# A change to a kernel

A Trainium2 kernel in raw Bass. Each change is traced through the code before it is run; then its result is given, and at the end why.

## The inputs

From the reference program:

~~~python
D_MODEL = 1024
BATCH = 1
SEQ = 256
DEPTH = 1
HEAD_DIM = 64
N_HEADS_MIX = 8
BRANCH_WIDTH = N_HEADS_MIX * HEAD_DIM
N_BRANCHES = 3
IDX_HEADS = 16
IDX_DIM = 64
TOPK_MAX = 256
Q_BLOCK = 128
D_FF = 4 * D_MODEL
LN_EPS = 1e-5
DEEPNORM_ALPHA = (2.0 * DEPTH) ** 0.25
DEEPNORM_BETA = (8.0 * DEPTH) ** -0.25
FORGET_BIAS_MEAN = 3.0
IN_SIZES = (
    BRANCH_WIDTH, BRANCH_WIDTH, BRANCH_WIDTH,
    IDX_HEADS * IDX_DIM, IDX_DIM, IDX_HEADS,
    BRANCH_WIDTH, BRANCH_WIDTH, BRANCH_WIDTH,
    N_HEADS_MIX,
    BRANCH_WIDTH, BRANCH_WIDTH, BRANCH_WIDTH,
    N_BRANCHES * D_MODEL,
)
V_SECTIONS = (2, 8, 12)
IN_COLS = sum(IN_SIZES)
CHUNK = 64
EPS = 1e-6
HG_HEADS = 8
HG_DK = 128
HG_DV = D_MODEL // HG_HEADS
HG_WIDTH_K = HG_HEADS * HG_DK
HG_WIDTH_V = HG_HEADS * HG_DV
GDN_QK_HEADS = 8
GDN_V_HEADS = 16
GDN_DK = 128
GDN_DV = 128
GDN_WIDTH_K = GDN_QK_HEADS * GDN_DK
GDN_WIDTH_V = GDN_V_HEADS * GDN_DV
CONV_K = 4
D_FF_2 = 2816
IN_WIDTH = sum(IN_SIZES_2)
def setup_inputs(seed=0):
    out = dict(first_inputs(seed))
    for name, value in second_inputs(seed + 1).items():
        if name != "x":
            out[name + "_2"] = value
    return out
def setup_inputs(seed=0):
    import zlib
    import numpy as np
    out = dict(_drawn_inputs(seed))
    spreads = {}
    factors = {'b_forget': 59.528,
     'hgrn_lb_logits_2': 3.314,
     'hgrn_out_norm_2': 4.25,
     'gdn_out_norm_2': 3.673,
     'ffn2_norm_2': 3.152}
    for name, (base, spread) in spreads.items():
        noise = np.random.default_rng([zlib.crc32(name.encode()), seed]).standard_normal(out[name].shape)
        drawn = base * np.exp(spread * noise) if base else spread * noise
        out[name] = __import__('jax').numpy.asarray(drawn.astype(out[name].dtype))
    for name, factor in factors.items():
        out[name] = (out[name] * factor).astype(out[name].dtype)
    return out
~~~

## The kernel

This version passes the check below. Parts that the changes do not touch are left out, as marked.

~~~python
from contextlib import ExitStack
import concourse.bass as bass
from concourse import mybir
ALU = mybir.AluOpType
ACT = mybir.ActivationFunctionType
AX_X = mybir.AxisListType.X
F32 = mybir.dt.float32
F32R = mybir.dt.float32r
I32 = mybir.dt.int32
ds = bass.ds
P = 128
T = 256
TT = T // P
D = 1024
KT = D // P
HD = 64
NH = 8
BW = NH * HD
PAIRS = NH // 2
IDXH = 16
SMALL = IDXH + NH
# ... lines 22 to 25 left out
CHUNK = KT * CW
RING = 3
# ... lines 28 to 34 left out
(O_QA, O_KA, O_VA, O_QI, O_KI, O_WI, O_QF, O_KF, O_VF, O_FG, O_QS, O_KS, O_VS, O_G) = [
    sum(SIZES[:i]) for i in range(len(SIZES))]
WK = 1024
GH = 8
VH = 2 * GH
# ... lines 40 to 65 left out
def emit(nc, ctx, a, out):
    def sb(name, shape, dt=F32):
        return ctx.enter_context(nc.sbuf_tensor(name, shape, dt))
    def sem(name):
        return ctx.enter_context(nc.semaphore(name))
    w_raw = sb("w_raw", [P, RING, CHUNK])
    w_hi = sb("w_hi", [P, RING, CHUNK], F32R)
    w_lo = sb("w_lo", [P, RING, CHUNK], F32R)
    xa = sb("xa", [P, 2, KT, T], F32R)
    xa_hi, xa_lo = xa[:, 0, :, :], xa[:, 1, :, :]
    xb = sb("xb", [P, 2, 16, T], F32R)
    xb_hi, xb_lo = xb[:, 0, :, :], xb[:, 1, :, :]
    res = sb("res", [P, TT, D])
    ident = sb("ident", [P, P])
# ... lines 80 to 104 left out
    ki_t = carve(T)
    wi = grid(carve(TT * SMALL), i=TT, h=SMALL)
    bfor = carve(NH)
    fgx = grid(carve(TT * NH), i=TT, h=NH)
    fgn = grid(carve(TT * NH), i=TT, h=NH)
    log_f = grid(carve(TT * NH), i=TT, h=NH)
    c_f = grid(carve(TT * NH), i=TT, h=NH)
# ... lines 112 to 115 left out
    wi_t = qs_t
# ... lines 117 to 131 left out
    spare.at = ARENA - 2560
# ... lines 133 to 135 left out
    late.at = 24 * T + 64
# ... lines 137 to 145 left out
    keep.at = ARENA - 320
# ... lines 147 to 186 left out
    vn0, vn1 = (grid(mix(2 * P), e=2, c=P) for _ in range(2))
# ... lines 188 to 190 left out
    zd = grid(mix(2 * P), i=TT, e=2, c=HD)
    yc = vn0
    ntc = grid(vn1.rearrange("p e c -> p (e c)"), i=TT, e=2, c=HD)
    xc, n21 = (grid(mix(2 * P), i=TT, e=2, c=HD) for _ in range(2))
    assert mix.at <= ARENA - 320 and late_end <= ARENA - 320, (mix.at, late_end)
    fin_row = rows[:, 0, :]
    gain1, gain_mix, gain2 = mrg, mrg2, mrg
    G = ctx.enter_context(nc.psum_tensor("G", [P, 2, 512], F32))
    M = ctx.enter_context(nc.psum_tensor("M", [P, 6, 512], F32))
    def wide_bank(n, j):
        return G[:, n, :] if j == 0 else M[:, 4 + n, :]
    def halved(ap, l, side):
        return ap.rearrange("p (n h s) -> p n h s", h=2, s=1 << l)[:, :, side, :]
    def crossed(ap, apart, l):
        a = ap.ap
        return bass.AP(ap.tensor, ap.offset, [list(a[0]), [apart, TT], [2 << l, HD >> l], [1, 1 << l]])
    def packed(ap, l):
        return ap.rearrange("p (n s) -> p n s", s=1 << l)
    def halved4(x, l, side):
        return halved(x.rearrange("p i e c -> p (i e c)"), l, side).rearrange("p (x n) s -> p x n s", x=4)
    def x_half(i, h):
        return M[:, 2 * i + h, :].rearrange("p (k t) -> p k t", t=P)
    def quad(ap, side):
        return ap[HD * side:HD * side + HD, :, :, HD * side:HD * side + HD].rearrange("p i e c -> p (i e) c")
    def kept(ap, side):
        return ap[HD * side:HD * side + HD, :, :, :].rearrange("p i e c -> p (i e) c")
    def yh_bank(tile):
        return (G[:, 0, 0:T], G[:, 1, 0:T], M[:, 2, 0:T], M[:, 0, 0:T])[tile % 4]
    x_loaded = [sem(f"x_loaded{i}") for i in range(TT)]
    par_loaded = sem("par_loaded")
    rows_loaded = sem("rows_loaded")
    gains_loaded = sem("gains_loaded")
    y_first, y_half = sem("y_first"), sem("y_half")
    summed0, half_summed, summed1 = sem("summed0"), sem("half_summed"), sem("summed1")
    normed0, half_normed, normed1 = sem("normed0"), sem("half_normed"), sem("normed1")
# ... lines 226 to 228 left out
    w_loaded = [sem(f"w_loaded{s}") for s in range(RING)]
    slot_passed = sem("slot_passed")
    waited = sem("waited")
    hi_ready = sem("hi_ready")
    lo_ready = sem("lo_ready")
# ... lines 234 to 243 stand in the diff
    z_done, sp_ready, lom_ready, later_done, lb_ready, ex_ready, stick_ready = (
        sem(n) for n in ("z_done", "sp_ready", "lom_ready", "later_done", "lb_ready", "ex_ready", "stick_ready"))
    sc_done = [sem("sa_done"), sem("sf_done")]
    max_ready = [sem("maxa_ready"), sem("maxf_ready")]
    exp_ready = [sem("expa_ready"), sem("expf_ready")]
# ... lines 249 to 255 left out
        sem(n) for n in ("branch_used", "mrg_ready", "mh_ready", "ml_ready"))
    var_ready = sem("var_ready")
    ffr_ready, hh_ready, h_ready, ff_squared = (
        sem(n) for n in ("ffr_ready", "hh_ready", "h_ready", "ff_squared"))
# ... lines 260 to 263 left out
        sem(n) for n in ("ab_ready", "abln_ready", "g_ready", "gsum_done", "lb_exp"))
    hpv_done, hsq_ready, hss_done, hrs_ready, hfin, lt2_ready, qk_ready = (
        sem(n) for n in ("hpv_done", "hsq_ready", "hss_done", "hrs_ready", "hfin", "lt2_ready", "qk_ready"))
    eh_ready, lnf_ready, dd_ready, lev_exp, wl_ready, lev_done, sc_used, tok_done, tok_ready = (
        sem(n) for n in ("eh_ready", "lnf_ready", "dd_ready", "lev_exp", "wl_ready", "lev_done", "sc_used", "tok_done",
                         "tok_ready"))
    conv_ready, tap_ready, sq_ready, ss_done, rs_ready, vt_done, v_ready, gbc_ready, gam_done, lt_pre, lt_ready = (
        sem(n) for n in ("conv_ready", "tap_ready", "sq_ready", "ss_done", "rs_ready", "vt_done", "v_ready",
                         "gbc_ready", "gam_done", "lt_pre", "lt_ready"))
    qn_ready, kq_done, y0_ready, t_done, t_ready, ffn_step = (
        sem(n) for n in ("qn_ready", "kq_done", "y0_ready", "t_done", "t_ready", "ffn_step"))
    zz_done, zc_ready, ww_done, wt_done, xx_ready, yy_ready, yt_done, xc_ready, ntc_ready = (
        sem(n) for n in ("zz_done", "zc_ready", "ww_done", "wt_done", "xx_ready", "yy_ready", "yt_done", "xc_ready",
                         "ntc_ready"))
    vn0_done, vn0_ready, cross_done, r1_ready, vn1_done, vn1_ready, go_done = (
        sem(n) for n in ("vn0_done", "vn0_ready", "cross_done", "r1_ready", "vn1_done", "vn1_ready", "go_done"))
    gsq_ready, gss_done, grs_ready, ogh_ready, ogl_ready = (
        sem(n) for n in ("gsq_ready", "gss_done", "grs_ready", "ogh_ready", "ogl_ready"))
    gate_tanh, gate2_tanh = sem("gate_tanh"), sem("gate2_tanh")
    ohh_ready, ohl_ready, ym_ready, ymh_ready, yml_ready = (
        sem(n) for n in ("ohh_ready", "ohl_ready", "ym_ready", "ymh_ready", "yml_ready"))
    block = ctx.enter_context(nc.Block())
    w_in = a["w_in"][0].rearrange("(k p) c -> p k c", p=P)
    w_br = a["w_branch"][0].rearrange("i (k p) c -> i p k c", p=P)
    w_out = a["w_out"][0].rearrange("(k p) c -> p k c", p=P)
    w_f1 = a["w_ff1"][0].rearrange("(k p) c -> p k c", p=P)
    w_f2 = a["w_ff2"][0].rearrange("(k p) c -> p k c", p=P)
    w_up1, w_down1, w_in2, w_bh, w_bg, w_out2, w_up2, w_down2 = (
        a[name][0].rearrange("(k p) c -> p k c", p=P) for name in (
            "ffn1_w_in_2", "ffn1_w_out_2", "w_in_2", "w_branch_hgrn_2", "w_branch_gdn_2", "w_out_2",
# ... lines 294 to 305 stand in the diff
        return ring[:, slot, :].rearrange("p (k c) -> p k c", c=D)
    @block.sync
    def _(sp):
        def slot_free(c):
            if isinstance(c, int) and c < RING:
# ... lines 311 to 313 left out
        def load_cols(c, slot, w, col):
            slot_free(c)
            for k in (0, KT // 2):
                sp.dma_start(cols(w_raw, slot)[:, k:k + KT // 2, :], w[:, k:k + KT // 2, ds(col, CW)]
                             ).then_inc(w_loaded[slot], 16)
        def load_two(c, slot, w, col0, col1):
            slot_free(c)
            sp.dma_start(cols(w_raw, slot)[:, :, 0:P], w[:, :, ds(col0, P)]).then_inc(w_loaded[slot], 16)
            sp.dma_start(cols(w_raw, slot)[:, :, P:CW], w[:, :, ds(col1, P)]).then_inc(w_loaded[slot], 16)
        def load_tok(c, slot, part, h):
            slot_free(c)
            k = slice(4 * part, 4 * part + 4)
            for at, col in ((0, O_HI), (P, O_HG)):
                sp.dma_start(rows4(w_raw, slot)[:, :, at:at + P], w_in2[:, k, ds(col + h * P, P)]).then_inc(w_loaded[slot], 16)
            sp.dma_start(rows4(w_raw, slot)[:, :, T:2 * T], w_in2[:, k, ds(O_GZ + h * CW, CW)]).then_inc(w_loaded[slot], 16)
        def load_rows(c, slot, w, k):
# ... lines 330 to 345 stand in the diff
        for u in range(4):
            c = FIRST["gates"] + u
            load_cols(c, c % RING, w_in, O_G + CW * u)
        c0 = FIRST["pairs"]
        with sp.Fori(0, PAIRS) as p:
            for j, (q, k) in enumerate(((O_QS, O_KS), (O_QA, O_KA), (O_QF, O_KF), (O_VF, O_VS))):
                load_two(c0 + j + p * 6, (c0 + j) % RING, w_in, q + p * P, k + p * P)
            for j in range(2):
                load_cols(c0 + 4 + j + p * 6, (c0 + 4 + j) % RING, w_in, O_G + CW * (4 + j) + p * (2 * CW))
        c0 = FIRST["branch"]
        with sp.Fori(0, 2) as half:
            for i in range(3):
# ... lines 358 to 360 left out
                view = w_raw[:, slot, :].rearrange("p (k c) -> p k c", c=512)
                for k in (0, 2):
                    sp.dma_start(view[:, k:k + 2, :], w_br[i][:, k:k + 2, ds(half * 512, 512)]
                                 ).then_inc(w_loaded[slot], 16)
        for u in range(4):
            c = FIRST["wout"] + u
            load_rows(c, c % RING, w_out, 2 * u)
            if u == 0:
                for n in range(3):
                    sp.wait_ge(ol_ready[n], PAIRS + 1)
                for i, name in enumerate(("ln1_g", "ln1_b")):
                    sp.dma_start(rows[:, i, :], a[name][0].partition_broadcast(P)).then_inc(rows_loaded, 16)
# ... lines 373 to 377 left out
                sp.dma_start(ab2[:, 0, :], a["gdn_a_log_2"][0].partition_broadcast(P)).then_inc(vecs_loaded, 16)
                sp.dma_start(ab2[:, 1, :], a["gdn_dt_bias_2"][0].partition_broadcast(P)).then_inc(vecs_loaded, 16)
# ... lines 380 to 382 left out
        for row, name in ((gain1, "ffn1_norm_2"), (gain_mix, "mix_norm_2")):
            sp.dma_start(row, a[name][0].partition_broadcast(P)).then_inc(gains_loaded, 16)
# ... lines 385 to 393 left out
        for i, name in enumerate(("ln2_g", "ln2_b")):
            sp.dma_start(rows[:, i, :], a[name][0].partition_broadcast(P)).then_inc(rows_loaded, 16)
# ... lines 396 to 419 left out
        for n in range(8):
# ... lines 421 to 423 left out
            for k in (0, 8):
                sp.dma_start(view[:, k:k + 8, :], w_bg[:, k:k + 8, P * n:P * n + P]).then_inc(w_loaded[c % RING], 16)
# ... lines 426 to 428 left out
        sp.dma_start(gain2, a["ffn2_norm_2"][0].partition_broadcast(P)).then_inc(gains_loaded, 16)
        sp.dma_start(fin_row, a["final_norm_2"].partition_broadcast(P)).then_inc(gains_loaded, 16)
# ... lines 431 to 440 left out
    def _(pool):
# ... lines 442 to 445 left out
        def settle():
            pool.wait_ge(built, b[0])
# ... lines 448 to 492 left out
        for n in range(1, 3):
            pool.wait_ge(ln_scaled, n)
            nc.gpsimd.tensor_tensor(res[:, 0, :], tmp[:, 0, :], rows[:, 1, :], ALU.add).then_inc(normed0, 1)
    BUILT_ID = 3
    BUILT_MASKS = 2 + 1 + 6 + NH + 2 + 6
    BUILT_ALL = BUILT_MASKS + 7 * 6
    @block.scalar
    def _(act):
        def settle():
            nc.scalar.drain()
        def split(base, i=0, step=0):
            slot, c = base % RING, base + i * step
            if isinstance(c, int) and c >= CHUNKS:
                return
# ... lines 507 to 516 stand in the diff
            act.wait_ge(gemm_done, base + i * step - RING + 1)
            part = slice(CHUNK // 2 * h, CHUNK // 2 * (h + 1))
            ins = nc.scalar.activation(w_hi[:, slot, part], w_raw[:, slot, part], ACT.Copy)
            if h == 1:
                ins.then_inc(hi_ready, 1)
        def split_half(c, h):
            slot = c % RING
            act.wait_ge(w_loaded[slot], loads(c))
            act.wait_ge(gemm_done, c - RING + 1)
            part = slice(CHUNK // 2 * h, CHUNK // 2 * (h + 1))
            ins = nc.scalar.activation(w_hi[:, slot, part], w_raw[:, slot, part], ACT.Copy)
            if h == 1:
                ins.then_inc(hi_ready, 1)
        def x_hi(n):
            for i in range(TT):
                for h in range(2):
                    act.wait_ge(xt_done, 4 * n + 2 * i + h + 1)
                    nc.scalar.activation(xa_hi[:, 4 * h:4 * h + 4, P * i:P * i + P], x_half(i, h), ACT.Copy).then_inc(xh_ready, 1)
# ... lines 535 to 546 stand in the diff
        settle()
        nc.scalar.activation(fgn, fgn, ACT.Ln, bias=1.0).then_inc(fln_ready, 1)
        def relu_dots(u):
            act.wait_ge(dots_done, u + 1)
            if u >= 1:
                act.wait_ge(relu_used, u)
            nc.scalar.activation(relu_d, M[:, 0:4, 0:3 * P], ACT.Relu).then_inc(relu_ready, 1)
        def gate_copy(c, bank, tile):
            act.wait_ge(gemm_done, c + 1)
            nc.scalar.activation(gates[:, ds(tile, 2), :].rearrange("p n t -> p (n t)"), G[:, bank, :],
                                 ACT.Copy).then_inc(evac[bank], 1)
        for c in range(FIRST["qi"], FIRST["pairs"]):
            split(c + RING)
# ... lines 560 to 564 left out
        def softmax_exp(n, lg, p):
            act.wait_ge(max_ready[n], p + 1)
            for e in range(2):
                for i, (lo_, hi_) in enumerate(((0, P), (P, 3 * P))):
# ... lines 569 to 571 left out
        def pt_copy(n, bank, dst, p):
            act.wait_ge(pt_done[n], p + 1)
            nc.scalar.activation(dst, M[:, bank:bank + 2, 0:3 * P], ACT.Copy).then_inc(pt_ready[n], 1)
        def o_hi(n, bank, p):
            act.wait_ge(o_done[n], p + 1)
            nc.scalar.activation(xb_hi[:, ds(4 * n + p, 1), :].rearrange("p k t -> p (k t)"),
                                 M[:, bank, 0:T], ACT.Copy).then_inc(oh_ready[n], 1)
# ... lines 579 to 603 left out
        with act.Fori(0, 2) as half:
# ... lines 605 to 609 left out
            nc.scalar.activation(xa_hi[:, ds(half * 4, 4), :].rearrange("p k t -> p (k t)"), mrg,
                                 ACT.Copy, scale=0.5).then_inc(mh_ready, 1)
# ... lines 612 to 620 left out
        def ln_scale(n):
            act.wait_ge(ln_centred, n)
            settle()
            nc.scalar.activation(tmp[:, 0, :], tmp[:, 0, :], ACT.Copy, scale=stat[:, 34:35]).then_inc(ln_scaled, 1)
# ... lines 625 to 631 left out
        def ff_relu(c, n):
            act.wait_ge(gemm_done, c + 1)
            nc.scalar.activation(ffr[:, 0, :], G[:, n, :], ACT.Relu).then_inc(ffr_ready, 1)
        def ff_hi(g):
            r = g % 3
            act.wait_ge(ff_squared, g + 1)
            nc.scalar.activation(xb_hi[:, 2 * r:2 * r + 2, :].rearrange("p k t -> p (k t)"), ffs[:, r, :],
                                 ACT.Copy).then_inc(hh_ready, 1)
# ... lines 640 to 673 left out
        def ffn(c0, h0):
            def hidden(c, i, step, n, k, tile, last=False):
                if last:
                    act.wait_ge(gemm_done, c + 1)
                    nc.scalar.activation(ffn_s[:, n, :], G[:, n, 0:T], ACT.Silu).then_inc(ffr_ready, 1)
# ... lines 679 to 682 left out
                nc.scalar.activation(xb_hi[:, tile, :], ffn_h[:, n, :], ACT.Copy).then_inc(hh_ready, 1)
# ... lines 684 to 729 left out
        def head(i, gemm, main):
# ... lines 731 to 735 left out
            def chunk_done(j):
                act.wait_ge(gemm_done, c0 + j + 1 + i * 6)
            def raw_copy(j):
# ... lines 739 to 741 left out
                nc.scalar.activation(raw[:, 2 * j:2 * j + 2, 4:4 + T], G[:, 1 - j, :].rearrange("p (n t) -> p n t", n=2),
                                     ACT.Copy).then_inc(evac[1 - j], 1)
# ... lines 744 to 780 left out
            def o_hi(n, k0, k1):
                if n == 1:
                    act.wait_ge(gemm_done, FIRST["yh"])
                act.wait_ge(hfin, k1)
                nc.scalar.activation(xa_hi[:, k0:k1, :], o_h[:, k0:k1, :], ACT.Copy).then_inc(ohh_ready, 1)
            def y_copy(l):
# ... lines 787 to 789 left out
                if l == 0:
                    nc.scalar.activation(yc.rearrange("p i c -> p (i c)"), M[:, 5, 0:T], ACT.Copy).then_inc(yy_ready, 1)
                elif l < LEVELS - 2:
                    nc.scalar.activation(halved(yc.rearrange("p i c -> p (i c)"), l, 1), halved(M[:, 5, 0:T], l, 1),
                                         ACT.Copy).then_inc(yy_ready, 1)
                else:
                    nc.scalar.activation(yc[:, :, HD:P], M[:, 5, 0:T].rearrange("p (i c) -> p i c", i=TT)[:, :, HD:P],
                                         ACT.Copy).then_inc(yy_ready, 1)
# ... lines 798 to 819 left out
            if main:
                act.wait_ge(gemm_done, c0 + i * 6)
                nc.scalar.activation(tok[:, 1, :], M[:, 0, :], ACT.Copy).then_inc(tok_ready, 1)
# ... lines 823 to 867 left out
            if main:
                act.wait_ge(evac[1], EV_HEADS[1] + 3 + (i - 1) * 3)
# ... lines 870 to 879 left out
            if gemm:
                settle()
                nc.scalar.activation(eh, G[:, 1, T:2 * T], ACT.Exp, scale=-1.0).then_inc(evac[1], 1)
# ... lines 883 to 907 left out
            if gemm:
                act.wait_ge(vt_done, i + 1)
                nc.scalar.activation(vsd, M[:, 2, :].rearrange("p (i e c) -> p i e c", i=TT, e=2), ACT.Copy).then_inc(v_ready, 1)
# ... lines 911 to 919 left out
                nc.scalar.activation(gates2[:, ds(i, 1), :, :].rearrange("p n b t -> p (n b t)"), G[:, 0, :], ACT.Copy
                                     ).then_inc(evac[0], 1)
# ... lines 922 to 930 left out
            if gemm:
# ... lines 932 to 937 left out
                nc.scalar.activation(xi, x0, ACT.Copy).then_inc(t_ready, 1)
# ... lines 939 to 950 left out
        for u in range(4):
            act.wait_ge(ym_ready, 2 * u + 2)
            nc.scalar.activation(xa_hi[:, 2 * u:2 * u + 2, :], o_h[:, 2 * u:2 * u + 2, :], ACT.Copy).then_inc(ymh_ready, 1)
# ... lines 954 to 968 left out
    def _(dve):
        v = nc.vector
        def settle():
            v.drain()
        def low_of(dst, src, hi):
            return v.tensor_tensor(dst, src, hi.bitcast(F32), ALU.subtract)
        def w_low(base, i=0, step=0):
            slot, c = base % RING, base + i * step
            if isinstance(c, int) and c >= CHUNKS:
                return
            dve.wait_ge(hi_ready, c + 1)
            low_of(w_lo[:, slot, :], w_raw[:, slot, :], w_hi[:, slot, :]).then_inc(lo_ready, 1)
        def w_low_half(base, h, i=0, step=0):
            slot = base % RING
            dve.wait_ge(hi_ready, base + i * step + 1)
            part = slice(CHUNK // 2 * h, CHUNK // 2 * (h + 1))
            ins = low_of(w_lo[:, slot, part], w_raw[:, slot, part], w_hi[:, slot, part])
            if h == 1:
                ins.then_inc(lo_ready, 1)
        def x_low_half(n, h):
            for i in range(TT):
                dve.wait_ge(xh_ready, 4 * n + 2 * i + h + 1)
                low_of(xa_lo[:, 4 * h:4 * h + 4, P * i:P * i + P], x_half(i, h),
                       xa_hi[:, 4 * h:4 * h + 4, P * i:P * i + P]).then_inc(xl_ready, 1)
# ... lines 993 to 999 stand in the diff
            c = FIRST["qi"] + u
            dve.wait_ge(gemm_done, c + 1)
            if u >= 2:
                dve.wait_ge(dots_done, u - 1)
            v.tensor_copy(qi_t[:, u % 2, :], G[:, c % 2, :]).then_inc(evac[c % 2], 1)
        w_low(1)
        w_low(2)
        dve.wait_ge(gemm_done, 1)
        v.tensor_copy(ki_t, G[:, 0, 0:T])
        v.tensor_copy(wi_t[0:SMALL, :], G[0:SMALL, 0, T:2 * T]).then_inc(evac[0], 1)
        w_low(3)
        qi_copy(0)
        dve.wait_ge(wi_done, 1)
        v.tensor_copy(wi, M[:, 4, 0:TT * SMALL].rearrange("p (i h) -> p i h", i=TT))
        settle()
# ... lines 1015 to 1021 stand in the diff
                h = 4 * u + e
                for i, (lo_, hi_) in enumerate(((0, P), (P, 3 * P))):
                    if h == 0:
                        ins = v.tensor_scalar(score[:, lo_:hi_], relu_d[:, e, lo_:hi_], wi[:, i, h:h + 1], None, ALU.mult)
                    else:
                        ins = v.scalar_tensor_tensor(out=score[:, lo_:hi_], in0=relu_d[:, e, lo_:hi_],
                                                     scalar=wi[:, i, h:h + 1], in1=score[:, lo_:hi_],
                                                     op0=ALU.mult, op1=ALU.add)
                if e == 3:
                    ins.then_inc(relu_used, 1)
                settle()
        def va_copy(u):
            c = FIRST["va"] + u
            dve.wait_ge(gemm_done, c + 1)
# ... lines 1036 to 1048 stand in the diff
        qi_copy(3)
        w_low(7)
        add_scores(2)
        va_copy(0)
        w_low(8)
        add_scores(3)
# ... lines 1055 to 1060 left out
        for r in range(TOPK // 8):
            if r in (1, 4, 7):
                w_low(10 + (r - 1) // 3)
            for i, (lo_, hi_) in enumerate(tiles):
                v.max(out=top8[:, i, :], in_=score[:, lo_:hi_])
            settle()
            for i, (lo_, hi_) in enumerate(tiles):
# ... lines 1068 to 1076 left out
        def pair_copy(j, p, q_t, k_t):
            dve.wait_ge(gemm_done, c0 + j + 1 + p * 6)
            bank = (c0 + j) % 2
            v.tensor_scalar(q_t, G[:, bank, 0:T], HD ** -0.5, None, ALU.mult)
            v.tensor_copy(k_t, G[:, bank, T:2 * T]).then_inc(evac[bank], 1)
# ... lines 1082 to 1101 left out
        with dve.Fori(0, PAIRS) as p:
            v.tensor_copy(cq, c_f[:, :, ds(p * 2, 2)]).then_inc(fbc_ready, 1)
# ... lines 1104 to 1127 left out
            dve.wait_ge(gemm_done, c0 + 4 + p * 6)
            v.tensor_copy(vfs, G[:, (c0 + 3) % 2, :].rearrange("p (i c) -> p i c", i=TT)).then_inc(evac[(c0 + 3) % 2], 1)
# ... lines 1130 to 1149 left out
        with dve.Fori(0, 2) as half:
            for i in range(3):
                dve.wait_ge(gate_tanh, i + 1 + half * 3)
                dve.wait_ge(gemm_done, c0 + i + 1 + half * 3)
# ... lines 1154 to 1168 left out
            v.scalar_tensor_tensor(out=xa_lo[:, ds(half * 4, 4), :].rearrange("p k t -> p (k t)"), in0=mrg, scalar=0.5,
                                   in1=xa_hi[:, ds(half * 4, 4), :].rearrange("p k t -> p (k t)").bitcast(F32),
                                   op0=ALU.mult, op1=ALU.subtract).then_inc(ml_ready, 1)
# ... lines 1172 to 1178 left out
        def layer_norm(n, c):
# ... lines 1180 to 1194 left out
            for h, (lo_, hi_) in enumerate(halves):
                if h == 0:
                    dve.wait_ge(y_half, n)
                else:
                    dve.wait_ge(gemm_done, c)
# ... lines 1200 to 1224 left out
        for n, lo_, hi_ in ((0, 0, GH), (1, GH, 2 * GH)):
# ... lines 1226 to 1230 left out
        v.tensor_tensor(lb1, vec[:, V_LB0:V_LB0 + GH], vec[:, V_LB1:V_LB1 + GH], ALU.subtract).then_inc(vec_ready, 1)
        def ff_square(c, g):
            r, n = g % 3, g % 2
            if g in (0, FF_STEPS - 1):
# ... lines 1235 to 1237 left out
                v.drain().then_inc(evac[n], 1)
            else:
                dve.wait_ge(gemm_done, c + 1)
# ... lines 1241 to 1243 left out
                ins.then_inc(evac[n], 1)
# ... lines 1245 to 1369 left out
        def delta_gate(i):
            dve.wait_ge(grs_ready, i)
            for b in range(TT):
                for e in range(2):
                    x, at = 2 * b + e, T + P * e
# ... lines 1375 to 1383 left out
        def head(i, gemm, main):
# ... lines 1385 to 1549 left out
            if gemm:
                dve.wait_ge(evac[1], EV_HEADS[1] + 2 + i * 3)
                v.tensor_scalar(eh, eh, 2.0 ** 62, None, ALU.min).then_inc(eh_ready, 1)
            if main:
# ... lines 1554 to 1557 left out
                if not gemm:
                    dve.wait_ge(ohh_ready, 3)
                    gain_low(xa_lo[:, GH - 1, :], M[:, 1, T:2 * T], V_HN, xa_hi[:, GH - 1, :]).then_inc(ohl_ready, 1)
# ... lines 1561 to 1575 left out
            if gemm:
# ... lines 1577 to 1612 left out
                v.tensor_copy(tok[:, 0, :], G[:, 1, :]).then_inc(evac[1], 1)
# ... lines 1614 to 1619 left out
        def sum_low(u):
            dve.wait_ge(ymh_ready, u + 1)
            low_of(xa_lo[:, 2 * u:2 * u + 2, :], o_h[:, 2 * u:2 * u + 2, :], xa_hi[:, 2 * u:2 * u + 2, :]).then_inc(yml_ready, 1)
        dve.wait_ge(gate2_tanh, GH)
        for n in range(4):
            dve.wait_ge(gemm_done, FIRST["yh"] + n + 1)
            for tile in (2 * n, 2 * n + 1):
                v.scalar_tensor_tensor(out=o_h[:, tile, :], in0=gates2[:, tile, 0, :], scalar=1.0, in1=yh_bank(tile),
                                       op0=ALU.add, op1=ALU.mult).then_inc(evac[tile % 2] if n % 2 == 0 else yh_used, 1)
# ... lines 1629 to 1633 left out
        for n in range(8):
            dve.wait_ge(gemm_done, FIRST["yg"] + n + 1)
            v.tensor_reduce(hrs, G[:, n % 2, :].rearrange("p (h t) -> p t h", h=2), AX_X, ALU.add).then_inc(evac[n % 2], 1)
# ... lines 1637 to 1656 left out
    def _(pe):
        mm = nc.tensor.matmul
        def weights_ready(c):
            pe.wait_ge(lo_ready, c + 1)
# ... lines 1661 to 1668 left out
        def wide_gemm(slot, n):
            wh, wl = cols(w_hi, slot), cols(w_lo, slot)
            for j in range(2):
                bank, at = wide_bank(n, j), P * j
# ... lines 1673 to 1677 left out
            ins.then_inc(gemm_done, 1)
        def first_gemm(slot, bank, n, groups=2):
            wh, wl = cols(w_hi, slot), cols(w_lo, slot)
            for j in range(groups):
                out_, at = bank[:, T * j:T * j + T], slice(P * j, P * j + P)
                for k in range(KT):
                    if j == 0 and k % 4 == 0:
                        pe.wait_ge(xh_ready, 4 * n + 3 + k // 4)
                    mm(out_, wl[:, k, at], xa_hi[:, k, :], start=k == 0, stop=False)
                    mm(out_, wh[:, k, at], xa_hi[:, k, :], start=False, stop=False)
                for k in range(KT):
                    if j == 0 and k % 4 == 0:
                        pe.wait_ge(xl_ready, 4 * n + 2 + k // 2)
                    ins = mm(out_, wh[:, k, at], xa_lo[:, k, :], start=False, stop=k == KT - 1)
            ins.then_inc(gemm_done, 1)
        def col_gemm(slot, bank, widths=(P, P), between=None):
            wh, wl = cols(w_hi, slot), cols(w_lo, slot)
# ... lines 1695 to 1700 left out
            ins.then_inc(gemm_done, 1)
        def tok_gemm(slot, bank):
            wh, wl = cols(w_hi, slot), cols(w_lo, slot)
# ... lines 1704 to 1708 left out
            ins.then_inc(gemm_done, 1)
        def row_half(slot, x, i, k, h, first, last_):
            wh, wl = rows2(w_hi, slot), rows2(w_lo, slot)
# ... lines 1712 to 1714 left out
        def row_gemm(slot, x, first):
# ... lines 1716 to 1719 left out
            ins.then_inc(gemm_done, 1)
        def last_rows(slot1, x1, slot2, x2, ready):
# ... lines 1722 to 1732 left out
            ins.then_inc(gemm_done, 1)
            for h in range(2):
                for k in range(2):
                    ins = row_half(slot2, x2, 1, k, h, False, k == 1)
                ins.then_inc(y_half if h == 0 else gemm_done, 1)
        def x_rows(hi, lo, k):
            return hi[:, k:k + 2, :], lo[:, k:k + 2, :]
        def transposed(src, i, h):
            for k in range(4):
                at = P * (4 * h + k)
                ins = nc.tensor.transpose(x_half(i, h)[:, k, :], src[:, i, at:at + P], ident[:])
            ins.then_inc(xt_done, 1)
        def spin(count):
            for _ in range(count):
                mm(M[:, 4, 0:512], ident[:], lmask[:, 0:4, :].rearrange("p l c -> p (l c)"), start=True, stop=True)
        def normed(src, n, spins):
            spin(spins[0])
            pe.wait_ge(normed0, n)
            transposed(src, 0, 0)
            transposed(src, 0, 1)
            spin(spins[1])
            pe.wait_ge(half_normed, n)
            transposed(src, 1, 0)
# ... lines 1756 to 1773 stand in the diff
                if j == 0:
                    weights_ready(c)
# ... lines 1776 to 1782 stand in the diff
        def static_chunk(c, gemm):
            weights_ready(c)
            bank_free(c)
            gemm(c % RING, G[:, c % 2, :])
        def dots(u):
            c = FIRST["qi"] + u
            pe.wait_ge(evac[c % 2], c // 2 + 1)
            if u >= 1:
                pe.wait_ge(relu_ready, u)
            for e in range(4):
                lo_ = HD * (e % 2)
                q = qi_t[lo_:lo_ + HD, u % 2, T * (e // 2):T * (e // 2) + T]
                k = ki_t[lo_:lo_ + HD, :]
# ... lines 1796 to 1798 left out
        high_first(1, G[:, 1, :])
        pe.wait_ge(evac[0], 1)
        for i in range(TT):
            ins = nc.tensor.transpose(M[:, 4, SMALL * i:SMALL * i + SMALL], wi_t[0:SMALL, P * i:P * i + P],
                                      ident[0:SMALL, 0:SMALL])
# ... lines 1804 to 1810 stand in the diff
        mm(M[:, 5, NH:2 * NH], tri[:], log_f[:, 1, :], start=False, stop=True).then_inc(cum_done, 1)
        static_chunk(3, col_gemm)
        dots(1)
        static_chunk(4, col_gemm)
        dots(2)
        static_chunk(5, tok_gemm)
        dots(3)
        static_chunk(6, tok_gemm)
        for c in range(FIRST["gates"], FIRST["pairs"]):
# ... lines 1820 to 1826 stand in the diff
            gemm((c0 + j) % RING, G[:, (c0 + j) % 2, :])
        def copied(j, p):
            pe.wait_ge(evac[(c0 + j) % 2], (c0 + j) // 2 + 1 + p * 3)
        def scores(n, bank, q, k, p):
            for e in range(2):
                lo_ = HD * e
                mm(M[:, bank + e, 0:P], q[lo_:lo_ + HD, 0:P], k[lo_:lo_ + HD, 0:P], start=True, stop=True)
                ins = mm(M[:, bank + e, P:3 * P], q[lo_:lo_ + HD, P:T], k[lo_:lo_ + HD, :], start=True, stop=True)
            ins.then_inc(sc_done[n], 1)
        def prob_t(n, bank, lg, p):
            pe.wait_ge(prob_ready[n], p + 1)
            for e in range(2):
                for b in range(3):
                    ins = nc.tensor.transpose(M[:, bank + e, P * b:P * b + P], lg[:, e, P * b:P * b + P], ident[:])
            ins.then_inc(pt_done[n], 1)
        def values(n, bank, v0, v1, pt):
            for e in range(2):
                o = M[HD * e:HD * e + HD, bank, 0:T]
                mm(o, v0[:, HD * e:HD * e + HD], pt[:, e, 0:T], start=True, stop=False)
                ins = mm(o[:, P:T], v1[:, HD * e:HD * e + HD], pt[:, e, T:3 * P], start=False, stop=True)
# ... lines 1847 to 1888 left out
        for n in range(6):
# ... lines 1890 to 1895 left out
            wh = w_hi[:, slot, :].rearrange("p (k c) -> p k c", c=512)
            wl = w_lo[:, slot, :].rearrange("p (k c) -> p k c", c=512)
# ... lines 1898 to 1902 left out
            ins.then_inc(gemm_done, 1)
# ... lines 1904 to 1917 left out
        nc.tensor.transpose(M[:, 4, P:2 * P], conv_rows, ident[:]).then_inc(vec_done, 1)
        c0 = FIRST["ff"]
        for g in range(FF_STEPS):
            n, c = g % 2, c0 + max(2 * g - 1, 0)
            weights_ready(c)
            pe.wait_ge(evac[n], EV_FF[n] + g // 2)
# ... lines 1924 to 1940 left out
        def ffn(c0, ev, h0, n_x):
            def up(c, i, step, n, turn, last=False):
                weights_ready(c + i * step)
                pe.wait_ge(evac[n], ev[n] + turn)
# ... lines 1945 to 1979 left out
        pe.wait_ge(evac[0], EV_BA)
        first_gemm(c % RING, G[:, 0, :], 3, 1)
        def ab_turned():
            pe.wait_ge(ab_copied, 1)
            for i in range(TT):
                at = 2 * VH * i
# ... lines 1986 to 2000 left out
        def yh_part(tile, k0, k1):
            c = FIRST["yh"] + tile // 2
            if k0 == 0:
                weights_ready(c)
                if tile < 2:
                    pe.wait_ge(evac[tile], EV_Y[tile])
                elif tile == 2:
                    pe.wait_ge(sc_used, 7 + (GH - 1) * 9)
                elif tile in (4, 5):
                    pe.wait_ge(evac[tile - 4], EV_Y[tile - 4] + 1)
                elif tile in (6, 7):
                    pe.wait_ge(yh_used, tile - 5)
            wh, wl = cols(w_hi, c % RING), cols(w_lo, c % RING)
            at = P * (tile % 2)
# ... lines 2015 to 2017 left out
            if k1 == KT and tile % 2 == 1:
                ins.then_inc(gemm_done, 1)
# ... lines 2020 to 2031 left out
        def head(i, gemm, main):
            def token_quarter(n):
                part, b, k0 = n // 4, n % 4 // 2, 2 * (n % 2)
# ... lines 2035 to 2038 left out
                wh, wl = rows4(w_hi, (c0 + 4 + part) % RING), rows4(w_lo, (c0 + 4 + part) % RING)
# ... lines 2040 to 2048 left out
            def quarter(n, part=None):
# ... lines 2050 to 2058 left out
                wh, wl = cols(w_hi, slot), cols(w_lo, slot)
                t = n // 2
                k0, k1 = {None: (0, 4), 0: (0, 2), 1: (2, 4)}[part]
# ... lines 2062 to 2075 left out
            def level(l):
# ... lines 2077 to 2090 left out
                if l > 0:
                    out_ = M[:, 0, P:T] if l == 8 else M[:, 2 - 2 * (l % 2), 0:P]
# ... lines 2093 to 2241 left out
            if gemm:
                pe.wait_ge(y0_ready, i + 1)
                for b in range(TT):
                    for e in range(2):
                        at = T * b + P * e
# ... lines 2247 to 2260 left out
        for n in range(8):
# ... lines 2262 to 2264 left out
            wh = w_hi[:, c % RING, :].rearrange("p (k c) -> p k c", c=P)
# ... lines 2266 to 2304 left out
~~~

## The check

Each version is built for the chip and then run in the instruction-level simulator with its race detector on. The run must end, and the outputs must be finite and agree with the reference within bounds. A version can fail by a data race, a semaphore race, a deadlock, NaN or inf, wrong values, a read of memory that it has not written, or a refusal by the build. The simulator fills memory that was never written with NaN and refuses most reads of bytes that still belong to an earlier tile.

## Change 1, to the kernel above

~~~diff
--- before.py
+++ after.py
@@ -234,10 +234,10 @@
     gemm_done = sem("gemm_done")
     evac = [sem(f"evac{b}") for b in range(2)]
     built = sem("built")
+    index_hi = sem("index_hi")
     xt_done, xh_ready, xl_ready = sem("xt_done"), sem("xh_ready"), sem("xl_ready")
     dots_done, relu_ready, relu_used = sem("dots_done"), sem("relu_ready"), sem("relu_used")
-    fg_ready, fln_ready, logf_ready, cum_done, c_ready = (
-        sem(n) for n in ("fg_ready", "fln_ready", "logf_ready", "cum_done", "c_ready"))
+    forget_step, fln_ready, cum_done = (sem(n) for n in ("forget_step", "fln_ready", "cum_done"))
     va_ready = sem("va_ready")
     wi_done, ab_copied, ab_done = sem("wi_done"), sem("ab_copied"), sem("ab_done")
     fbc_ready, ck_done, mck_ready = sem("fbc_ready"), sem("ck_done"), sem("mck_ready")
@@ -294,12 +294,16 @@
             "ffn2_w_in_2", "ffn2_w_out_2"))
     def cols(ring, slot):
         return ring[:, slot, :].rearrange("p (k c) -> p k c", c=CW)
+    def index_cols(ring):
+        return cols(ring, 0)[:, :, 0:P].rearrange("p k (s c) -> p k s c", s=2)
+    def index_raw():
+        return cols(w_raw, 0)[:, :, HD:P].unsqueeze(2).to_broadcast([P, KT, 2, HD])
     def small_cols(ring):
-        return cols(ring, 0)[:, :, 0:P + SMALL]
+        return cols(ring, 0)[:, :, P:P + SMALL]
     def loads(c):
         tok_chunks = [FIRST["heads"] + 6 * h + j for h in range(GH) for j in (4, 5)]
         third = sum(1 for n in tok_chunks if n <= c and n % RING == c % RING)
-        return 32 * (c // RING + 1) + (16 if c % RING == 0 else 0) + 16 * third
+        return 32 * (c // RING + 1) + 16 * third
     def rows4(ring, slot):
         return ring[:, slot, :].rearrange("p (k c) -> p k c", c=512)
     def rows2(ring, slot):
@@ -330,16 +334,14 @@
             slot_free(c)
             for j in range(2):
                 sp.dma_start(rows2(w_raw, slot)[:, j:j + 1, :], w[:, ds(k + j, 1), :]).then_inc(w_loaded[slot], 16)
-        x_in = a["x"][0].rearrange("(i p) d -> i p d", p=P)
-        for i in range(TT):
-            sp.dma_start(res[:, i, :], x_in[i]).then_inc(x_loaded[i], 16)
-        small = cols(w_raw, 0)
-        for lo_, col, n in ((0, O_KI, HD), (HD, O_KI, HD + IDXH), (P + IDXH, O_FG, NH)):
-            sp.dma_start(small[:, :, lo_:lo_ + n], w_in[:, :, col:col + n]).then_inc(w_loaded[0], 16)
-        sp.dma_start(bfor, a["b_forget"][0].partition_broadcast(P)).then_inc(par_loaded, 16)
+        x_in = a["x"][0].rearrange("(i p) d -> p i d", p=P)
+        for h in range(2):
+            sp.dma_start(res[:, :, 512 * h:512 * h + 512], x_in[:, :, 512 * h:512 * h + 512]).then_inc(x_loaded[h], 16)
         for u in range(4):
             c = FIRST["qi"] + u
             load_cols(c, c % RING, w_in, O_QI + CW * u)
+            if u == 1:
+                sp.dma_start(bfor, a["b_forget"][0].partition_broadcast(P)).then_inc(par_loaded, 16)
         for u in range(2):
             c = FIRST["va"] + u
             load_cols(c, c % RING, w_in, O_VA + CW * u)
@@ -507,10 +509,7 @@
             act.wait_ge(w_loaded[slot], loads(base) + i * (loads(base + step) - loads(base)))
             if base >= RING:
                 act.wait_ge(gemm_done, c - RING + 1)
-            if isinstance(c, int) and c == 0:
-                nc.scalar.activation(small_cols(w_hi), small_cols(w_raw), ACT.Copy).then_inc(hi_ready, 1)
-            else:
-                nc.scalar.activation(w_hi[:, slot, :], w_raw[:, slot, :], ACT.Copy).then_inc(hi_ready, 1)
+            nc.scalar.activation(w_hi[:, slot, :], w_raw[:, slot, :], ACT.Copy).then_inc(hi_ready, 1)
         def split_part(base, h, i, step):
             slot = base % RING
             act.wait_ge(w_loaded[slot], loads(base) + i * (loads(base + step) - loads(base)))
@@ -535,12 +534,19 @@
         def log_exp_set():
             nc.scalar.add_instruction(mybir.InstLoadActFuncSet(
                 name=nc.get_next_instruction_name(), engine=mybir.EngineType.Activation, act_func_set_id=LOG_EXP_SET))
+        for lo_, col, n in ((HD, O_KI, HD + IDXH), (P + IDXH, O_FG, NH)):
+            act.dma_start(cols(w_raw, 0)[:, :, lo_:lo_ + n], w_in[:, :, col:col + n]).then_inc(w_loaded[0], 16)
         log_exp_set()
-        x_hi(0)
-        split(0)
+        for h in range(2):
+            for i in range(TT):
+                act.wait_ge(xt_done, 2 * h + i + 1)
+                nc.scalar.activation(xa_hi[:, 4 * h:4 * h + 4, P * i:P * i + P], x_half(i, h), ACT.Copy).then_inc(xh_ready, 1)
+            if h == 0:
+                act.wait_ge(w_loaded[0], loads(0))
+                nc.scalar.activation(small_cols(w_hi), small_cols(w_raw), ACT.Copy).then_inc(hi_ready, 1)
         for c in range(1, RING + 1):
             split(c)
-        act.wait_ge(fg_ready, 1)
+        act.wait_ge(forget_step, 1)
         nc.scalar.activation(fgn, fgx, ACT.Abs)
         settle()
         nc.scalar.activation(fgn, fgn, ACT.Exp, scale=-1.0)
@@ -993,7 +999,14 @@
         def x_low(n):
             x_low_half(n, 0)
             x_low_half(n, 1)
-        x_low(0)
+        dve.wait_ge(w_loaded[0], loads(0))
+        v.tensor_copy(index_cols(w_hi), index_raw()).then_inc(index_hi, 1)
+        for h in range(2):
+            for i in range(TT):
+                dve.wait_ge(xh_ready, 2 * h + i + 1)
+                low_of(xa_lo[:, 4 * h:4 * h + 4, P * i:P * i + P], x_half(i, h),
+                       xa_hi[:, 4 * h:4 * h + 4, P * i:P * i + P]).then_inc(xl_ready, 1)
+        low_of(index_cols(w_lo), index_raw(), index_cols(w_hi))
         dve.wait_ge(hi_ready, 1)
         low_of(small_cols(w_lo), small_cols(w_raw), small_cols(w_hi)).then_inc(lo_ready, 1)
         def qi_copy(u):
@@ -1015,7 +1028,7 @@
         dve.wait_ge(par_loaded, 16)
         v.tensor_tensor(fgx, wi[:, :, IDXH:SMALL], bfor.unsqueeze(1).to_broadcast([P, TT, NH]), ALU.add)
         settle()
-        v.tensor_scalar(log_f, fgx, 0.0, None, ALU.min).then_inc(fg_ready, 1)
+        v.tensor_scalar(log_f, fgx, 0.0, None, ALU.min).then_inc(forget_step, 1)
         def add_scores(u):
             dve.wait_ge(relu_ready, u + 1)
             for e in range(4):
@@ -1036,13 +1049,13 @@
             v.tensor_copy(va[:, :, CW * u:CW * u + CW], G[:, c % 2, :].rearrange("p (i c) -> p i c", i=TT)
                           ).then_inc(evac[c % 2], 1)
         dve.wait_ge(fln_ready, 1)
-        v.tensor_tensor(log_f, log_f, fgn, ALU.subtract).then_inc(logf_ready, 1)
+        v.tensor_tensor(log_f, log_f, fgn, ALU.subtract).then_inc(forget_step, 1)
         w_low(4)
         qi_copy(1)
         w_low(5)
         add_scores(0)
         dve.wait_ge(cum_done, 1)
-        v.tensor_copy(c_f, M[:, 5, 0:TT * NH].rearrange("p (i h) -> p i h", i=TT)).then_inc(c_ready, 1)
+        v.tensor_copy(c_f, M[:, 5, 0:TT * NH].rearrange("p (i h) -> p i h", i=TT)).then_inc(forget_step, 1)
         qi_copy(2)
         w_low(6)
         add_scores(1)
@@ -1756,18 +1769,15 @@
             pe.wait_ge(normed1, n)
             transposed(src, 1, 1)
         pe.wait_ge(built, BUILT_ID)
-        for i in range(TT):
-            pe.wait_ge(x_loaded[i], 16)
-            for h in range(2):
+        for h in range(2):
+            pe.wait_ge(x_loaded[h], 16)
+            for i in range(TT):
                 transposed(res, i, h)
-        for _ in range(7):
-            mm(M[:, 4, 0:P], ident[:], ident[:], start=True, stop=True)
-        pe.wait_ge(xl_ready, 4)
-        def high_first(c, bank, widths=(P, P)):
+        def high_first(c, bank):
             wh, wl = cols(w_hi, c % RING), cols(w_lo, c % RING)
             pe.wait_ge(hi_ready, c + 1)
-            for j, n in enumerate(widths):
-                out_, at = bank[0:n, T * j:T * j + T], slice(P * j, P * j + n)
+            for j in range(2):
+                out_, at = bank[:, T * j:T * j + T], slice(P * j, P * j + P)
                 for k in range(KT):
                     mm(out_, wh[:, k, at], xa_hi[:, k, :], start=k == 0, stop=False)
                     mm(out_, wh[:, k, at], xa_lo[:, k, :], start=False, stop=False)
@@ -1776,7 +1786,30 @@
                 for k in range(KT):
                     ins = mm(out_, wl[:, k, at], xa_hi[:, k, :], start=False, stop=k == KT - 1)
             ins.then_inc(gemm_done, 1)
-        high_first(0, G[:, 0, :], (P, SMALL))
+        def small_gemm():
+            wh, wl = cols(w_hi, 0), cols(w_lo, 0)
+            def part(j, n, w, x, k0, k1, last=False):
+                for k in range(k0, k1):
+                    ins = mm(G[0:n, 0, T * j:T * j + T], w[:, k, P * j:P * j + n], x[:, k, :],
+                             start=w is wh and x is xa_hi and j == 0 and k == 0, stop=last and k == KT - 1)
+                return ins
+            widths = ((0, P), (1, SMALL))
+            pe.wait_ge(index_hi, 1)
+            for h in range(2):
+                pe.wait_ge(xh_ready, 2 * h + 2)
+                if h == 0:
+                    pe.wait_ge(hi_ready, 1)
+                for j, n in widths:
+                    part(j, n, wh, xa_hi, 4 * h, 4 * h + 4)
+            for h in range(2):
+                pe.wait_ge(xl_ready, 2 * h + 2)
+                for j, n in widths:
+                    part(j, n, wh, xa_lo, 4 * h, 4 * h + 4)
+            weights_ready(0)
+            for j, n in widths:
+                ins = part(j, n, wl, xa_hi, 0, KT, True)
+            ins.then_inc(gemm_done, 1)
+        small_gemm()
         def bank_free(c):
             if c >= 2:
                 pe.wait_ge(evac[c % 2], c // 2)
@@ -1804,7 +1837,7 @@
         ins.then_inc(wi_done, 1)
         static_chunk(2, col_gemm)
         dots(0)
-        pe.wait_ge(logf_ready, 1)
+        pe.wait_ge(forget_step, 2)
         pe.wait_ge(built, BUILT_MASKS)
         mm(M[:, 5, 0:NH], tri[:], log_f[:, 0, :], start=True, stop=True)
         mm(M[:, 5, NH:2 * NH], ones[:], log_f[:, 0, :], start=True, stop=False)
@@ -1820,7 +1853,7 @@
             static_chunk(c, col_gemm)
         c0 = FIRST["pairs"]
         pe.wait_ge(relu_ready, 4)
-        pe.wait_ge(c_ready, 1)
+        pe.wait_ge(forget_step, 3)
         def pair_chunk(j, p, gemm):
             weights_ready(c0 + j + p * 6)
             pe.wait_ge(evac[(c0 + j) % 2], (c0 + j) // 2 + p * 3)
~~~

### Trace

1. The hunks, in order.
 - Semaphores: `index_hi` is added. `fg_ready`, `logf_ready` and `c_ready` become `forget_step`.
 - Helpers: `index_cols`, `index_raw`, `small_cols` (columns P:P+SMALL), and `loads` without the extra 16 for slot 0.
 - SP: x is loaded by column halves into `res`. The three small loads leave SP. `bfor` moves after u == 1.
 - ACT `split`: the c == 0 branch goes. ACT start: two DMAs into `w_raw` slot 0, then x-high copies in (h, i) order with the small-column split between the halves.
 - DVE start: a copy into `w_hi` columns 0:128, four x-low operations, the index low part, the small low part.
 - DVE and ACT forget gate: `forget_step` at 1, 2, 3.
 - PE: transposes in (h, i) order, seven warm-up matmuls and the `xl_ready` wait removed, `high_first` narrowed, `small_gemm` on bank G 0, waits on `forget_step` 2 and 3.

2. Weight columns. The old loads put KI at 0:64, KI and WI at 64:144, FG at 144:152. The new DMAs fill 64:144 and 144:152. Does anything read raw 0:64 of chunk 0? `index_raw()` reads HD:P broadcast over s = 2, and `small_cols` reads 128:152. ACT's full-slot split starts at c = 1. Nothing printed reads the unloaded 64 columns, and the duplicated KI comes out as before. Shapes are [128, 8, 2, 64] on both sides, and `halved4` shows the same number of dimensions elsewhere.

3. `w_loaded[0]` counts. Two DMAs of 16 give 32, and `loads(0)` = 32*(0+1) = 32. Chunk 3 gives 64 after two more. Could chunk 3's increments satisfy the new DVE wait for 32? Chunk 3's load replaces `w_raw` slot 0, whose last reader is the small `low_of`, which increments `lo_ready`. The body of `slot_free` is left out, so its exact wait is not shown. The DVE wait precedes that reader in the same stream, and nothing printed lets chunk 3 pass it.

4. The x path. PE fills (h0,i0), (h0,i1), (h1,i0), (h1,i1), so `xt_done` is 1, 2, 3, 4. ACT waits `2 * h + i + 1` = 1, 2, 3, 4, and DVE waits for the same `xh_ready` values. `transposed(res, i, h)` reads columns 512h to 512h+511, exactly the half behind `x_loaded[h]`. DVE reads an M bank only after ACT's copy of that bank. The totals stay 4, so the later `4 * n` offsets hold.

5. `small_gemm` in bank G 0. Two groups interleave: j = 0 covers columns 0:256 on 128 partitions, j = 1 covers columns 256:512 on 24 partitions. Does the missing start on j = 1 add to stale data? `start` is true only for wh, xa_hi, j = 0, k = 0, the first matmul issued. By the Trainium skill's PSUM page, a first matmul clears the written-bits of the whole 2 KiB bank over its quadrants, so j = 1's first matmul overwrites and later ones accumulate. `w is wh` and `x is xa_hi` compare the same objects. A second start would have wiped the other group, and there is none. Each group takes hi·hi, hi·lo and lo·hi over k = 0..7.

6. PE waits for the operands. `index_hi` ≥ 1 covers columns 0:128, `hi_ready` ≥ 1 covers 128:152, `xh_ready` 2 then 4 covers each half, `xl_ready` 2 then 4 likewise, and `lo_ready` ≥ 1 covers both low parts. The removed `pe.wait_ge(xl_ready, 4)` is replaced by h = 1's wait for 4, before chunk 1 and before `dots` overwrites M banks 0 to 3. The removed warm-up wrote M bank 4, which the wi transposes overwrite before DVE reads them.

7. Is there a cycle? ACT's DMAs carry no wait. DVE waits for 32, then for `xh_ready`. ACT waits for transposes, which need only `x_loaded` and `built`. PE waits come after. `bfor` follows chunks 1 and 2, which return early from `slot_free`. No loop forms.

8. `forget_step`. DVE increments to 1. ACT sees 1 and gives `fln_ready`. DVE sees that and increments to 2. PE sees 2 and gives `cum_done`. DVE sees that and increments to 3. Each value has one possible source, so the merged semaphore is sound.

9. Overwrite of `w_hi` slot 0. `split(3)` waits `gemm_done` ≥ 1, and that gemm waited `lo_ready` ≥ 1, which follows the DVE read of index high on the strict FIFO. Closed.

10. DVE's own dependency. `v.tensor_copy(index_cols(w_hi), index_raw()).then_inc(index_hi, 1)` writes `w_hi` columns 0:128. Later `low_of(index_cols(w_lo), index_raw(), index_cols(w_hi))` reads them. What orders the read after the write? Between them stand four waits on `xh_ready` and four `low_of` operations on x; there is no `settle()`, and DVE never waits on `index_hi`. Formerly the high part came from ACT and `dve.wait_ge(hi_ready, 1)` ordered it; that wait now stands after the index read and covers only ACT's columns.

11. Is there an indirect path? `index_hi` is awaited only by PE, in `small_gemm`, after all four transposes. `xh_ready` 1 to 4 comes from ACT, fed by `xt_done` 1 to 4, none of which follows `index_hi`. ACT's wait on `w_loaded[0]` does not involve DVE. So no semaphore chain leads from the copy's completion back to DVE.

12. Does program order suffice? The skill's VectorE page says the pipeline flush does not make a same-engine read-after-write safe; it adds that, as measured, one intervening DVE operation removes the stale read, so four would probably give right bytes on the chip. That is timing, not ordering by a semaphore or drain. The kernel itself drains such pairs even with another operation between: in `add_scores` each half of `score` is rewritten with the other half's instruction between, yet `settle()` follows each head, and `settle()` separates the `v.max` pair from what follows. A detector that goes by semaphores and drains reports this pair on every schedule.

13. Weighing. Counts, banks, accumulation flags and progress close. What remains is the unordered DVE write and read of `w_hi[:, 0, ...]` columns 0:128, present on every schedule. Values would probably be right, so the expected failure is a report of a data race near the start. The doubt is whether the detector accepts DVE order across four intervening instructions.

Verdict before the run: it fails with a data race (chance of passing: 35 in 100).

### Result

The version failed with a data race.

~~~text
RaceCondition: Single-core race (core 0)
READ(w_hi) without proper synchronization with prior op WRITE(w_hi) which is DVE instruction #1, but this READ is only synchronized with DVE instructions through #0.
Prior Instruction I-2282 : DVE TensorCopy wait:S[w_loaded0]>=32 out=[dt.float32r@w_hi_set:[[6144, 128], [256, 8], [1, 128]]] in=[dt.float32@w_raw_set+64:[[6144, 128], [256, 8], [0, 2], [1, 64]]]  update:S[index_hi]++1
Current Instruction I-2291 : DVE TensorTensor out=[dt.float32r@w_lo_set:[[6144, 128], [256, 8], [1, 128]]] in=[dt.float32@w_raw_set+64:[[6144, 128], [256, 8], [0, 2], [1, 64]], dt.float32@w_hi_set:[[6144, 128], [256, 8], [1, 128]]] op=AluOpType.subtract 
~~~

## Trying a fix

Step 10 found this fault. DVE instruction #1, I-2282, writes `w_hi` columns 0:128 and increments `index_hi`; I-2291 reads them while DVE is synchronized only through #0. The repair must order that read after the write; a DVE wait for `index_hi` at 1 before it does so.

~~~diff
--- before.py
+++ after.py
@@ -1007,4 +1007,5 @@
                 low_of(xa_lo[:, 4 * h:4 * h + 4, P * i:P * i + P], x_half(i, h),
                        xa_hi[:, 4 * h:4 * h + 4, P * i:P * i + P]).then_inc(xl_ready, 1)
+        dve.wait_ge(index_hi, 1)
         low_of(index_cols(w_lo), index_raw(), index_cols(w_hi))
         dve.wait_ge(hi_ready, 1)
~~~

The wait makes completion of I-2282 visible to DVE before the low part is formed. `index_hi` has one increment, issued earlier on the same queue, so the wait adds no cycle and changes no count; PE's wait stands. The later small low part already waits for `hi_ready`. The remaining risk is a second fault behind the first, likely in slot 0's reload through the left-out body of `slot_free` or in the interleaved groups of `small_gemm`. Chance of passing: 88 in 100.

The patched version stopped with an error in the simulator.

~~~text
RuntimeError: I-4044: start=False matmul into G outside an open accumulation group in that PSUM bank (none started, already stopped, or the data belongs to another group): missing start=True?
~~~

### A second try, on top of the first

The race on `w_hi` is gone; a fault that it hid now shows. I-4044 is a matmul into `G` with start=False; the message does not say which of its three reasons holds. In `small_gemm`, likely its place, only j = 0, k = 0 has a start, so j = 1 accumulates into columns 256:512 with none. In the last pass j = 0 also stops at k = 7 before j = 1's eight low-part matmuls. The change set this off by interleaving two groups where `high_first` ran each with its own start. Each group can be given a start and a stop of its own, but a second start in bank 0 would clear the first group's written-bits. A separate bank keeps the half-by-half order. `M` bank 5 fits: its next printed use is the cumulative sum, after DVE's copy.

~~~diff
--- before.py
+++ after.py
@@ -1021,5 +1021,5 @@
         dve.wait_ge(gemm_done, 1)
         v.tensor_copy(ki_t, G[:, 0, 0:T])
-        v.tensor_copy(wi_t[0:SMALL, :], G[0:SMALL, 0, T:2 * T]).then_inc(evac[0], 1)
+        v.tensor_copy(wi_t[0:SMALL, :], M[0:SMALL, 5, 0:T]).then_inc(evac[0], 1)
         w_low(3)
         qi_copy(0)
@@ -1792,6 +1792,6 @@
             def part(j, n, w, x, k0, k1, last=False):
                 for k in range(k0, k1):
-                    ins = mm(G[0:n, 0, T * j:T * j + T], w[:, k, P * j:P * j + n], x[:, k, :],
-                             start=w is wh and x is xa_hi and j == 0 and k == 0, stop=last and k == KT - 1)
+                    ins = mm((G[0:n, 0, 0:T], M[0:n, 5, 0:T])[j], w[:, k, P * j:P * j + n], x[:, k, :],
+                             start=w is wh and x is xa_hi and k == 0, stop=last and k == KT - 1)
                 return ins
             widths = ((0, P), (1, SMALL))
~~~

Each group now starts once and stops once in its own bank, whichever of the three reasons applied. DVE reads bank 5 after `gemm_done` 1, and PE writes the cumulative sum there only after `evac[0]` 1 and `forget_step` 2, so the reuse is ordered. No count changes, and `wi_t` receives the same 24 rows. The remaining risks are a left-out early use of `M` bank 5 and a further fault hidden behind this one. Chance of passing: 86 in 100.

The patched version passed the check.

The run confirms that waiting on `index_hi` and giving each group its own bank and start passes; it was not run on a chip. The bank move was not run alone, and no run separates the message's three reasons. The wait cures the race; it is not the only repair, since a `settle()` before the read would order it too. The bank move meets the simulator's rule on groups: by the written-bits account of step 5 the two groups in `G` would already add up rightly on a chip. The patch keeps the half-by-half passes, at the price of `M` bank 5. Running the two groups in turn in `G` was another way, giving up the interleaving.

## Why change 1 failed

The message gives the deciding rule for the race: program order on one engine does not synchronise a write with a later read. Before the change ACT wrote these columns, and `dve.wait_ge(hi_ready, 1)` stood before the subtraction.

The race hid a second fault. In this kernel the simulator refuses a start=False matmul outside an open accumulation group in its PSUM bank, where none was started, the group is already stopped, or the data belongs to another group. Step 5 argued from the written-bits alone, by which the Trainium skill's PSUM page lets a second group on other columns go without a start. Before the change `high_first` opened and closed each group in turn.

On a chip, harm from the race is unlikely: the Trainium skill's VectorE page measures that one intervening DVE operation removed the stale read, and here there are four. That is timing rather than a guarantee, and this kernel was not run on a chip.

The trace in hindsight. Steps 10 to 12 decided the race: they name the pair, follow both possible chains, and count four waits and four subtractions between, which the code confirms. Step 12's reading of the skill page is accurate.

Steps 3 and 7 lean on the left-out body of `slot_free`; step 3 says so, while step 7's "return early from `slot_free`" is a guess there.

The result settles step 13's doubt: the detector does not accept DVE order across intervening instructions. Step 13's statement that accumulation flags close did not hold in the check. Step 5's account of the written-bits agrees with the PSUM page, but with the race gone the simulator refused a start=False matmul into `G`. The patched version, with a bank and a start for each group, passed, so the counts of steps 3, 4 and 8 and the progress of step 7 held in that run.

To carry over. When a change moves the producer of a buffer onto the engine that later reads it, check that a drain or a semaphore wait reached by the new write stands before the read. Intervening instructions, and waits fed by other chains, do not count for the race detector. When a change interleaves two accumulation groups, check also that every start=False matmul falls inside an open accumulation group in its PSUM bank and quadrants, one that is started and not already stopped, and that no start in between clears the other group's written-bits; in this kernel an argument from the written-bits alone did not satisfy the simulator.
